# A change to a kernel

A Trainium2 kernel in raw Bass. Each change is traced through the code before it is run; then its result is given, and at the end why.

## The inputs

From the reference program:

~~~python
D_MODEL = 1024
BATCH = 1
SEQ = 512
DEPTH = 1
GDN_HEADS = 8
GDN_DK = 128
GDN_DV = 128
SSD_HEADS = 16
SSD_HEADDIM = 64
SSD_GROUPS = 2
SSD_STATE = 128
CONV_K = 4
CHUNK = 64
D_FF = 2816
FFN_CONV_K = 3
EPS = 1e-6
GDN_QK = GDN_HEADS * GDN_DK
GDN_V = GDN_HEADS * GDN_DV
SSD_D = SSD_HEADS * SSD_HEADDIM
SSD_BC = SSD_GROUPS * SSD_STATE
SSD_HPG = SSD_HEADS // SSD_GROUPS
MIX_WIDTH = GDN_V + SSD_D
GDN_CONV_CH = 2 * GDN_QK + GDN_V
SSD_CONV_CH = SSD_D + 2 * SSD_BC
IN_SPLITS = (GDN_QK, GDN_QK, GDN_V, GDN_V, GDN_HEADS, GDN_HEADS,
             SSD_D, SSD_D, SSD_BC, SSD_BC, SSD_HEADS)
D_IN_PROJ = sum(IN_SPLITS)
DEPTH_2 = 2
Q_BLOCK = 128
NORM_EPS = 1e-6
SB_HEADS = 8
SB_HEAD_DIM = 64
SB_WIDTH = SB_HEADS * SB_HEAD_DIM
POOL_WINDOWS = (2, 4, 8, 16)
POOL_GROUPS = len(POOL_WINDOWS)
POOL_WIDTH = D_MODEL - SB_WIDTH
POOL_GROUP_DIM = POOL_WIDTH // POOL_GROUPS
EVEN_IN_WIDTH = 3 * SB_WIDTH + POOL_WIDTH
EVEN_MIX_WIDTH = SB_WIDTH + POOL_WIDTH
GLA_HEADS = 4
def setup_inputs(seed=0):
    out = dict(first_inputs(seed))
    for name, value in second_inputs(seed + 1).items():
        if name != "x":
            out[name + "_2"] = value
    return out
def setup_inputs(seed=0):
    import zlib
    import numpy as np
    out = dict(_drawn_inputs(seed))
    spreads = {}
    factors = {'ffn_conv_b': 2.775,
     'mix_norm_even_2': 5.283,
     'sb_q_gain_2': 8.0,
     'sb_k_gain_2': 8.0,
     'mix_norm_odd_2': 4.386,
     'gla_b_a_2': 26.933,
     'gla_o_gain_2': 23.639,
     'ffn_norm_2': 4.37,
     'ffn_conv_b_2': 8.0}
    for name, (base, spread) in spreads.items():
        noise = np.random.default_rng([zlib.crc32(name.encode()), seed]).standard_normal(out[name].shape)
        drawn = base * np.exp(spread * noise) if base else spread * noise
        out[name] = __import__('jax').numpy.asarray(drawn.astype(out[name].dtype))
    for name, factor in factors.items():
        out[name] = (out[name] * factor).astype(out[name].dtype)
    return out
~~~

## The kernel

This version passes the check below. Parts that the changes do not touch are left out, as marked.

~~~python
from contextlib import ExitStack
import numpy as np
import concourse.bass as bass
from concourse import mybir
F32 = mybir.dt.float32
F32R = mybir.dt.float32r
ALU = mybir.AluOpType
ACT = mybir.ActivationFunctionType
P = 128
S = 512
D = 1024
KD = D // P
F = 2816
KF = F // P
HALF = KF // 2
TILE = 4 * S
LINE = 128
RAW = 4
SPLIT = 2
# ... lines 20 to 22 left out
class Columns:
    def __init__(self):
        self.start, self.n = {}, 0
    def add(self, name, n):
# ... lines 27 to 37 left out
def program(nc, x_in, w8, w11, par_in, cst_in, small_in, out, plan):
    cols = columns()
    ctx = ExitStack()
    with ctx:
# ... lines 42 to 46 left out
        X = fixed("X", [P, KD * S])
        base_h = top[0]
        HH = fixed("HH", [P, KD * S], F32R)
        HL = fixed("HL", [P, KD * S], F32R)
        Y = nc.alloc_sbuf_tensor_at("Y", [P, KD * S], F32, offset=base_h)
        raw = [fixed(f"raw{j}", [P, HALF * P]) for j in range(RAW)]
        whi = [fixed(f"whi{j}", [P, HALF * P], F32R) for j in range(SPLIT)]
        wlo = [fixed(f"wlo{j}", [P, HALF * P], F32R) for j in range(SPLIT)]
        par = fixed("par", [P, cols.n])
        cst = fixed("cst", [P, 15 * P])
        small = fixed("small", [P, small_in.shape[1]])
        FREE = (top[0] + LINE - 1) // LINE * LINE
        TMP = (nc.sbuf_usable_end - 6 * TILE) // LINE * LINE
        def place(name, n, offset, dt=F32):
            assert offset >= FREE and offset + 4 * n <= nc.sbuf_usable_end, name
            return nc.alloc_sbuf_tensor_at(name, [P, n], dt, offset=offset)
        ident, ones, upper, lower, halves = (cst[:, k * P:(k + 1) * P] for k in range(5))
        neg_lower, neg_ones, hidden = (cst[:, k * P:(k + 1) * P] for k in range(12, 15))
        level = [cst[:, (5 + k) * P:(6 + k) * P] for k in range(7)]
        def col(name, k=0, n=1):
            c = cols.start[name] + k
            return par[:, c:c + n]
        def dcol(name, k):
            return par[:, bass.ds(k + cols.start[name], 1)]
        def tile(t, k):
            return t[:, k * S:(k + 1) * S]
        def dtile(t, k):
            return t[:, bass.ds(k * S, S)]
        sq = [place(f"sq{j}", S, TMP + j * TILE) for j in range(2)]
        hn = [place(f"hn{j}", S, TMP + (2 + j) * TILE) for j in range(2)]
        ln = place("ln", S, TMP + 4 * TILE)
        rs = place("rs", S, TMP + 5 * TILE)
# ... lines 79 to 87 left out
        acc = [ctx.enter_context(nc.psum_tensor(f"acc{j}", [P, S], F32)) for j in range(2)]
        bank = [ctx.enter_context(nc.psum_tensor(f"bank{j}", [P, S], F32)) for j in range(2, 8)]
        ss = bank[0]
# ... lines 91 to 95 left out
        params_in, small_loaded, x_loaded = sem("params_in"), sem("small_loaded"), [sem(f"x_loaded{j}") for j in range(KD // 2)]
        raw_in = [sem(f"raw_in{j}") for j in range(RAW)]
        w_hi_ready, w_lo_ready = sem("w_hi_ready"), sem("w_lo_ready")
        unit_done = sem("unit_done")
        acc_read = sem("acc_read")
        sq_ready, sq_summed, rms_ready = sem("sq_ready"), sem("sq_summed"), sem("rms_ready")
        sq_added = sem("sq_added")
        hn_ready, hh_ready, h_ready = sem("hn_ready"), sem("hh_ready"), sem("h_ready")
        tap_ready, conv_step = sem("tap_ready"), sem("conv_step")
        silu_ready, prod_ready, fh_ready, f_ready = (sem(n) for n in ("silu_ready", "prod_ready", "fh_ready", "f_ready"))
        scaled = sem("scaled")
# ... lines 107 to 112 stand in the diff
            kt = src.shape[2] // P
            def group(n0, u0, size, i):
                for j in range(size):
                    u, unit = u0 + j, n0 + j if i is None else i * RAW + (n0 + j)
                    if u >= RAW:
                        sp.wait_ge(w_lo_ready, at(u - RAW + 1, i, RAW))
                    sp.dma_start(raw[u % RAW][:, 0:kt * P],
                                 src[bass.ds(unit, 1), :, :].rearrange("a p c -> p (a c)")
                                 ).then_inc(raw_in[u % RAW], 16)
            head = count % RAW + (RAW if u0 == 0 else 0)
            group(n0, u0, head, None)
            with sp.Fori(0, (count - head) // RAW) as i:
                group(n0 + head, u0 + head, RAW, i)
# ... lines 126 to 132 stand in the diff
            hi, lo = (whi[u % SPLIT], wlo[u % SPLIT]) if first is None else first
            dve.wait_ge(w_hi_ready, at(u + 1, i, per))
            nc.vector.tensor_tensor(lo[:, 0:kt * P], raw[u % RAW][:, 0:kt * P],
                                    hi[:, 0:kt * P].bitcast(F32), ALU.subtract).then_inc(w_lo_ready, 1)
        def last_splits(split, eng, u, j, kt, nxt):
            if nxt is None:
# ... lines 139 to 151 left out
        def fan(pe, c, hi, lo, ready, after=None):
            u0, n = c["u"], c["fan"]
            w = [c["first"][j] if j < 2 else (whi[(u0 + j) % SPLIT], wlo[(u0 + j) % SPLIT]) for j in range(n)]
            pe.wait_ge(w_lo_ready, u0 + n)
            for k in range(KD):
                pe.wait_ge(ready[0], ready[1] + k + 1)
                for j in range(n):
# ... lines 159 to 162 left out
                    if k == KD - 1:
                        last.then_inc(unit_done, 1)
                if after and k in after:
                    after[k]()
        def multiply(pe, u, t, i, per, per_t, kt, hi, lo, start=True, stop=True, ready=None, part=None, c=None):
            w, a, m = u % SPLIT, acc[t % 2], None
            if c and u - c["u"] < len(c["spare"]) + 2:
                m = u - c["u"]
                a = accum(c, m)
            if not part:
                pe.wait_ge(w_lo_ready, at(u + 1, i, per))
                if m is not None:
                    pe.wait_ge(acc_read, c["t"])
                elif start and t >= 2:
                    pe.wait_ge(acc_read, at(t - 1, i, per_t))
            for k in range(kt) if part is None else range(kt * part // 4, kt * (part + 1) // 4):
                if ready:
                    pe.wait_ge(ready[0], ready[1] + k + 1)
                wh, wl = whi[w][:, k * P:(k + 1) * P], wlo[w][:, k * P:(k + 1) * P]
                nc.tensor.matmul(a[:, :], wh, tile(hi, k), start=start and k == 0, stop=False)
                nc.tensor.matmul(a[:, :], wh, tile(lo, k), start=False, stop=False)
# ... lines 184 to 222 stand in the diff
                act.wait_ge(*made(k))
                nc.scalar.activation(tile(HH, k), tile(X, k), ACT.Copy, scale=col(gain[0], gain[1] + k)).then_inc(hh_ready, 1)
                nc.scalar.activation(tile(squares, k), tile(X, k), ACT.Square).then_inc(sq_ready, 1)
            next_splits(split_hi, act, c["next"])
            rms_act(act, c["ssum"] + KD - POOLED + 1, c["rms"], D)
        def ahead_act(act, c, gain, made, k):
            act.wait_ge(*made(k))
            nc.scalar.activation(tile(HH, k), tile(X, k), ACT.Copy, scale=col(gain[0], gain[1] + k)).then_inc(hh_ready, 1)
            square(act, c, tile(X, k), k, sq, hn[0])
        def square(act, c, src, k, buffers, total):
            if k >= 3:
                act.wait_ge(sq_added, c["add"] + k - 2)
            nc.scalar.activation((buffers[k % 2] if k else total)[:, :], src, ACT.Square).then_inc(sq_ready, 1)
        def squares_pool(pool, c, buffers, total):
            for k in range(1, KD - 1):
                pool.wait_ge(sq_ready, c["sq"] + k + 1)
                if k > 1:
                    pool.wait_ge(sq_added, c["add"] + k - 1)
                nc.gpsimd.tensor_tensor(total[:, :], total[:, :], buffers[k % 2][:, :], ALU.add).then_inc(sq_added, 1)
        def squares_pe(pe, c, total):
            pe.wait_ge(sq_added, c["add"] + KD - 2)
            nc.tensor.matmul(ss[:, :], ones, total[:, :], start=True, stop=False).then_inc(sq_summed, 1)
        def last_square_pe(pe, c, buffers):
            pe.wait_ge(sq_ready, c["sq"] + KD)
            nc.tensor.matmul(ss[:, :], ones, buffers[(KD - 1) % 2][:, :], start=False, stop=True).then_inc(sq_summed, 1)
# ... lines 248 to 252 left out
        def later_low(dve, c, gain, k):
            dve.wait_ge(hh_ready, c["hh"] + k + 1)
            nc.vector.scalar_tensor_tensor(out=tile(HL, k), in0=tile(X, k), scalar=col(gain[0], gain[1] + k),
                                           in1=tile(HH, k).bitcast(F32), op0=ALU.mult,
                                           op1=ALU.subtract).then_inc(h_ready, 1)
        def later_pool(pool, c):
            for k in range(1, POOLED):
                pool.wait_ge(sq_ready, c["sq"] + k + 1)
                if k > 1:
                    pool.wait_ge(sq_added, c["add"] + k - 1)
                nc.gpsimd.tensor_tensor(tile(squares, 0), tile(squares, 0), tile(squares, k), ALU.add).then_inc(sq_added, 1)
        def later_pe(pe, c, k0=POOLED, k1=KD):
            for k in range(k0, k1):
                pe.wait_ge(sq_ready, c["sq"] + k + 1)
                nc.tensor.matmul(ss[:, :], ones, tile(squares, k), start=k == POOLED, stop=False).then_inc(sq_summed, 1)
            if k1 < KD:
                return
            pe.wait_ge(sq_added, c["add"] + POOLED - 1)
            nc.tensor.matmul(ss[:, :], ones, tile(squares, 0), start=False, stop=True).then_inc(sq_summed, 1)
# ... lines 272 to 277 left out
        def norm_pool(pool, c, hi=HH, lo=HL):
            for k in range(KD):
                pool.wait_ge(hh_ready, c["hh"] + k + 1)
                nc.gpsimd.tensor_tensor(tile(lo, k), hn[k % 2][:, :], tile(hi, k).bitcast(F32),
                                        ALU.subtract).then_inc(h_ready, 1)
# ... lines 283 to 306 left out
        def up_act(act, c):
            u0, t0, p0 = c["u"], c["t"], c["pair"]
            def body(g, i):
                def n(base, per):
                    return at(base + per * g, i, per)
                for j in range(4):
# ... lines 313 to 325 left out
                    if j % 2:
# ... lines 327 to 329 left out
                        pair = n(j // 2, 2)
# ... lines 331 to 354 left out
        def up_pool(pool, c):
            t0, p0 = c["t"], c["pair"]
            def body(g, i):
                def n(base, per):
                    return at(base + per * g, i, per)
                for b in range(2):
# ... lines 361 to 365 left out
                    pair = n(b, 2)
# ... lines 367 to 386 left out
        def back_pe(pe, c, kt, units, hi, lo, ready, square=False, first=None):
            u0, t0 = c["u"], c["t"]
            per = 4 // units
            def body(g, i):
                for j in range(4):
                    h = j % units
                    multiply(pe, u0 + 4 * g + j, t0 + per * g + j // units, i, 4, per, kt,
# ... lines 394 to 396 left out
                             ready=(ready[0], ready[1] + h * kt) if g == 0 and j < units else None)
# ... lines 398 to 445 left out
        GH, GC, CH = 4, 8, 64
# ... lines 447 to 532 left out
        def gla_dve(dve, c):
            u0, t0 = c["u"], c["t"]
            def lo(j):
# ... lines 536 to 612 left out
        def gla_pe(pe, c):
# ... lines 614 to 655 left out
            for n in range(GC):
                mult(R0 + n)
                if n % 2 == 0:
# ... lines 659 to 662 left out
                    for h in range(GH):
                        for m in range(2):
                            lo = CH * m
# ... lines 666 to 801 left out
        def sb_dve(dve, c):
            u0, t0 = c["u"], c["t"]
            def lo(j):
# ... lines 805 to 825 left out
            def normed(m):
# ... lines 827 to 830 left out
                gain = sb_qgain[:, 0:1] if m % 2 == 0 else col("sb_gain", 1)
# ... lines 832 to 896 left out
        def sb_pool(pool, c):
            step = 0
            for g in range(4):
                src, win = tile(sb_xb, g), tile(sb_win, g % 2)
                pool.wait_ge(acc_read, c["t"] + 4 + g + 1)
                for d in range(g + 1):
# ... lines 903 to 909 left out
                    src, step = dst, step + 2
# ... lines 911 to 925 left out
        def sb_pe(pe, c):
# ... lines 927 to 941 left out
            def scores(i):
# ... lines 943 to 945 left out
                for n in range(0, 8, 2):
# ... lines 947 to 955 left out
                    for b in SCORED[n:n + 2]:
                        nc.tensor.matmul(z_of(b)[:, 0:P], ident_r, hidden_r, start=False, stop=True,
                                         skip_group_check=True).then_inc(b_z, 1)
            def sums(i, blocks):
                for b in blocks:
# ... lines 961 to 964 left out
                    for jb in range(kb, 4):
# ... lines 966 to 968 left out
                        else:
                            m = neg_lower_r if jb == kb else neg_ones_r
                            for part, table in ((sb_r, HI_AT), (sb_r, SP_AT)):
                                nc.tensor.matmul(z_of(b, jb), m, of_block(part, table, (j, jb)), start=False, stop=False,
                                                 skip_group_check=True)
# ... lines 974 to 1027 left out
        NC, NH = S // P, 8
# ... lines 1029 to 1035 left out
        DL = place("DL", 8 * S, FREE + 32 * TILE, F32R)
        DH = place("DH", 8 * S, FREE + 40 * TILE, F32R)
# ... lines 1038 to 1044 left out
        l_tab, l_arg, l_soft = (place("l_" + n, S, FREE + k * TILE) for k, n in enumerate(("tab", "arg", "soft")))
        def chunk(t, k):
            return t[:, k * P:(k + 1) * P]
# ... lines 1048 to 1054 left out
            v = table[:, base:base + NC * cols_].rearrange("p (c n) -> p c n", c=NC)
            return v[:, :, h:h + 1].to_broadcast([P, NC, P])
        def head_col(table, k, h):
# ... lines 1058 to 1066 stand in the diff
            nc.scalar.activation(l_soft[:, 0:128], l_arg[:, 0:128], ACT.Abs).then_inc(a_steps, 1)
            act.wait_ge(a_steps, 2)
            nc.scalar.activation(l_soft[:, 0:128], l_soft[:, 0:128], ACT.Exp, scale=-1.0).then_inc(a_steps, 1)
            act.wait_ge(a_steps, 3)
            nc.scalar.activation(l_soft[:, 0:128], l_soft[:, 0:128], ACT.Ln, bias=1.0).then_inc(a_steps, 1)
        def beta_act(act):
            act.wait_ge(a_dve, 3)
# ... lines 1074 to 1087 stand in the diff
                                    col("rows", 0, 24).unsqueeze(1).to_broadcast([P, NC, 24]), ALU.add).then_inc(a_dve, 1)
        def softplus_dve(dve):
            dve.wait_ge(a_steps, 4)
            dve.wait_ge(a_dve, 2)
            nc.vector.scalar_tensor_tensor(out=t_soft[:, :], in0=l_arg[:, 0:128], scalar=0.0, in1=l_soft[:, 0:128],
                                           op0=ALU.max, op1=ALU.add).then_inc(a_dve, 1)
# ... lines 1094 to 1102 left out
                                           in1=t_beta[:, :].rearrange("p (c n) -> p c n", c=NC),
                                           op0=ALU.mult, op1=ALU.mult).then_inc(a_dve, 1)
# ... lines 1105 to 1112 stand in the diff
                nc.tensor.matmul(bank[1][:, 96 * k:96 * k + 96], m, t_ld[:, :], start=True, stop=True).then_inc(a_pe, 1)
        def at_tile(name, k, n=1):
            return place(name, n * S, FREE + k * TILE)
        c_tap, c_step, c_silu = sem("l_tap_ready"), sem("l_conv_step"), sem("l_silu_ready")
        def tap_act(act, c, cv):
            nc.scalar.activation(cv.out, acc[(c["t"] + cv.unit) % 2][:, :], ACT.Identity, scale=par[:, cv.col + 3:cv.col + 4],
                                 bias=par[:, cv.col + 4:cv.col + 5]).then_inc(c_tap, 1)
        def tap_dve(dve, c, cv, b):
            a, o = acc[(c["t"] + cv.unit) % 2], cv.out
# ... lines 1122 to 1125 left out
            nc.vector.scalar_tensor_tensor(out=o[:, b:S], in0=a[:, 0:S - b], scalar=par[:, cv.col + 3 - b:cv.col + 4 - b],
                                           in1=o[:, b:S], op0=ALU.mult, op1=ALU.add
                                           ).then_inc(acc_read if b == 3 else c_step, 1)
# ... lines 1129 to 1176 left out
        def prep_act(act, c):
            u0, t0 = c["u"], c["t"]
            def rms(p, i):
# ... lines 1180 to 1183 left out
                nc.scalar.activation(l_rs[k][:, :], bank[k][:, :], ACT.Ln, bias=col("eps")).then_inc(s_step, 1)
                act.wait_ge(s_step, 8 * p + i + 3)
# ... lines 1186 to 1192 stand in the diff
                p = h - 1
                act.wait_ge(unit_done, u0 + 2 * h + 1)
# ... lines 1195 to 1201 stand in the diff
                    act.wait_ge(acc_read, t0 + 2 * p + n + 1)
                    nc.scalar.activation(conv[p % 2][:, :], conv[p % 2][:, :], ACT.Silu).then_inc(s_step, 1)
                for k, conv in enumerate((conv_q, conv_k)):
# ... lines 1205 to 1207 left out
                    nc.scalar.activation(l_sq[k][:, :], conv[p % 2][:, :], ACT.Square).then_inc(s_sq, 1)
                act.wait_ge(unit_done, u0 + 2 * h + 2)
# ... lines 1210 to 1243 left out
        def inverse_dve(dve, batch, j0, j1):
# ... lines 1245 to 1250 left out
            for j in range(j0, j1):
# ... lines 1252 to 1258 left out
                nc.vector.tensor_tensor(x[:, j + 1:32, 0:j + 1], x[:, j + 1:32, 0:j + 1], t, ALU.subtract).then_inc(c_inv, 1)
            if j1 == 31:
                dve.wait_ge(c_inv, base + 62)
                nc.vector.tensor_copy(a, x.rearrange("p i j -> p j i")).then_inc(c_inv, 1)
# ... lines 1263 to 1279 stand in the diff
                    decayed_dve(dve, p - 1)
                if (h, 0) in INVERSE_A:
# ... lines 1282 to 1284 left out
                split_lo(dve, u0 + 3 + 2 * h, None, 0, KD)
# ... lines 1286 to 1295 left out
        def decays_pool(pool, h):
            if h:
                pool.wait_ge(p_prod, 3 * (h - 1) + GCB)
# ... lines 1299 to 1304 stand in the diff
                pool.wait_ge(s_e, p + 1)
                if p:
# ... lines 1307 to 1317 left out
        def four(out, lhs, rhs):
            for k in range(NC):
                last = nc.tensor.matmul(chunk(out, k), chunk(lhs, k), rhs if rhs is upper else chunk(rhs, k), start=True, stop=True)
# ... lines 1321 to 1326 left out
            pe.wait_ge(c_n, 2 * p + 2)
            four(bank[4], tile(KN, p), l_qn).then_inc(p_prod, 1)
# ... lines 1329 to 1349 stand in the diff
                four(bank[2], l_gb, upper).then_inc(p_prod, 1)
                unit(2 + 2 * h, 2)
                unit(2 + 2 * h, 3)
                if h < NH:
                    products(pe, p)
        def yt_act(act, h, l):
# ... lines 1356 to 1362 left out
            nc.scalar.activation(l_yt[:, :], bank[4][:, :], ACT.Copy).then_inc(s_yt, 1)
        def z_act(act, c, h):
            act.wait_ge(unit_done, c["u"] + 18 + 2 * h + 1)
# ... lines 1366 to 1371 left out
            nc.scalar.activation(l_z[h % 2][:, :], acc[(c["t"] + 18 + 2 * h) % 2][:, :], ACT.Silu).then_inc(acc_read, 1)
        def v_act(act, c, h):
            act.wait_ge(acc_read, c["t"] + 17 + 2 * h + 1)
            nc.scalar.activation(conv_v[:, :], conv_v[:, :], ACT.Silu).then_inc(s_v, 1)
        def s_act(act, c, j):
            act.wait_ge(acc_read, c["t"] + 33 + j + 1)
            nc.scalar.activation(tile(conv_out, j), tile(conv_out, j), ACT.Silu).then_inc(c_silu, 1)
        def o_rms_act(act, h):
            act.wait_ge(p_osum, h + 1)
            nc.scalar.activation(l_ors[:, :], bank[3][:, :], ACT.Ln, scale=1.0 / P, bias=col("eps")).then_inc(s_oln, 1)
            act.wait_ge(s_oln, h + 1)
            nc.scalar.activation(l_ors[:, :], l_ors[:, :], ACT.Exp, scale=-0.5).then_inc(s_ors, 1)
        def heads_act(act, c):
            u0 = c["u"]
            def vn(h, k):
# ... lines 1387 to 1389 left out
                nc.scalar.activation(l_vn[k % 2], bank[0][:, P:2 * P], ACT.Copy).then_inc(s_vn, 1)
# ... lines 1391 to 1395 left out
            for h in range(NH):
                act.wait_ge(unit_done, u0 + 19 + 2 * h + 1)
# ... lines 1398 to 1560 left out
        def heads_pe(pe, c):
            def unit(n, part):
                multiply(pe, c["u"] + n, c["t"] + n, None, 0, 0, KD, HH, HL, part=part)
# ... lines 1564 to 1615 left out
            def outputs(h, k):
# ... lines 1617 to 1624 left out
                if k < NC - 1:
                    nc.tensor.matmul(bank[0][:, 2 * P:3 * P], chunk(l_kd, k), l_vn[k % 2], start=True, stop=True).then_inc(p_s, 1)
# ... lines 1627 to 1640 left out
            for h in range(NH):
# ... lines 1642 to 1663 left out
                unit(b, 1)
                new_values(h, 3)
                unit(b, 2)
# ... lines 1667 to 1670 left out
                unit(b, 3)
                pe.wait_ge(s_sqo, h + 1)
                if more:
                    pe.wait_ge(c_vb, h + 2)
# ... lines 1675 to 1681 stand in the diff
                sp.dma_start(dram_head(a_dram, h), tile(AM, h).rearrange("p (c n) -> p c n", c=NC)).then_inc(a_stored, 16)
                sp.wait_ge(a_stored, 16 * (h + 1))
# ... lines 1684 to 1701 left out
            def load_x(h):
                if h:
                    sp.wait_ge(p_xyt, 2 * h)
# ... lines 1705 to 1716 stand in the diff
                        for h in range(NH):
                            sp.dma_start(dram_head(t, h), l_inv[:, 0:S].rearrange("p (c n) -> p c n", c=NC)).then_inc(z_filled, 16)
# ... lines 1719 to 1750 left out
        d_e, d_sq, d_ln, d_rs, d_zs = (sem("ssd_" + n) for n in ("exp_ready", "sq_ready", "ln_ready", "rs_ready", "z_silu"))
# ... lines 1752 to 2053 left out
        def mix_act(act, c):
            log_exp(act)
            for m, (k, h) in enumerate(MIX):
                u = c["u"] + m
                act.wait_ge(unit_done, u + 1)
# ... lines 2059 to 2066 left out
        def mix_dve(dve, c):
            for m, (k, h) in enumerate(MIX):
                u = c["u"] + m
                if h:
                    dve.wait_ge(unit_done, u + 1)
                    dve.wait_ge(sq_ready, c["sq"] + k + 1)
                    nc.vector.tensor_copy(tile(Y1, k), mix_acc(c, k)[:, :]).then_inc(acc_read, 1)
# ... lines 2074 to 2079 left out
        def mix_pe(pe, c):
            for m, (k, h) in enumerate(MIX):
                u, w, a = c["u"] + m, (c["u"] + m) % SPLIT, mix_acc(c, k)
                pe.wait_ge(w_lo_ready, u + 1)
                if h == 0 and k not in (2, 3):
                    pe.wait_ge(acc_read, c["t"] + k - 1)
                hi, lo = ((DH, DL), (HH, HL))[h]
                for j in range(KD):
                    if m in (0, 4):
                        pe.wait_ge(h_ready, c["h"] - 2 * KD + h * KD + j + 1)
                    wh, wl = whi[w][:, j * P:(j + 1) * P], wlo[w][:, j * P:(j + 1) * P]
                    nc.tensor.matmul(a[:, :], wh, tile(hi, j), start=h == 0 and j == 0, stop=False)
                    nc.tensor.matmul(a[:, :], wh, tile(lo, j), start=False, stop=False)
                    last = nc.tensor.matmul(a[:, :], wl, tile(hi, j), start=False, stop=h == 1 and j == KD - 1)
                last.then_inc(unit_done, 1)
# ... lines 2095 to 2099 left out
        def load_mix(sp, c):
            for m, (k, h) in enumerate(MIX):
                u = c["u"] + m
                sp.wait_ge(w_lo_ready, u - RAW + 1)
# ... lines 2104 to 2115 stand in the diff
        def l1_pool(pool, c):
            prep_pool(pool, c)
            heads_pool(pool, c)
            ssd_pool(pool, c)
        def l1_pe(pe, c):
            prep_pe(pe, c)
            heads_pe(pe, c)
# ... lines 2123 to 2129 stand in the diff
        AHEAD = (("sq", KD), ("ssum", 2), ("add", KD - 2), ("rms", 1), ("hh", KD), ("h", KD))
        for at_, (kind, arg) in enumerate(plan):
            c = dict(n)
            if kind in SPARE:
                at0 = 8 * FIRST[plan[at_ - 2]]
                c["fan"] = 3 if plan[at_ - 1][0] == "post" else 2
                c["spare"], c["first"] = [bank[b] for b in SPARE[kind]], first_weights[at0]
                stages[-2][2]["next_first"] = first_weights[at0]
# ... lines 2138 to 2144 stand in the diff
                stages[-2][2]["norms"] = (c, arg, made)
                c["ahead"] = True
                for key, more in AHEAD:
                    n[key] += more
                n["norm"] = c
            elif kind == "post":
                for key, more in (("rms", 1), ("hn", KD), ("x", KD)):
                    n[key] += more
                made = lambda k, x0=c["x"]: (x_ready, x0 + k + 1)
                later = dict(n)
                later["ahead"] = False
# ... lines 2156 to 2180 left out
            elif kind == "project":
                stages.append((kind, arg, c, at_ == len(plan) - 1))
                for key, more in (("u", KD), ("t", KD), ("w8", KD)):
                    n[key] += more
                made = lambda k, t0=c["t"]: (acc_read, t0 + k + 1)
            elif kind == "down":
                stages.append((kind, arg, c, at_ == len(plan) - 1))
                for key, more in (("u", 2 * KD), ("t", KD), ("w11", 2 * KD)) + ((("sq", KD), ("ssum", 2), ("add", KD - 2)) if arg else ()):
                    n[key] += more
                made = lambda k, t0=c["t"]: (acc_read, t0 + k + 1)
# ... lines 2191 to 2200 stand in the diff
                if kind == "up":
                    load_units(sp, w8, c["w8"], c["u"], 2 * KF)
                if kind == "gla":
                    load_units(sp, w8, c["w8"], c["u"], 25)
# ... lines 2205 to 2209 left out
                if kind == "sb":
                    load_units(sp, w8, c["w8"], c["u"], 16)
                if kind == "project":
                    load_units(sp, w8, c["w8"], c["u"], KD)
                if kind == "down":
                    load_units(sp, w11, c["w11"], c["u"], 2 * KD)
            for k in range(KD):
                sp.wait_ge(*made(k))
                sp.dma_start(out[:, k * S:(k + 1) * S], tile(X, k)).then_inc(out_stored, 16)
# ... lines 2219 to 2225 stand in the diff
                elif kind == "later":
                    tail_act(act, c, arg, more)
                elif kind == "post":
                    post_act(act, c, more[1], arg[1], more[2])
# ... lines 2230 to 2239 left out
                elif kind == "project":
                    back_act(act, c, KD, 1, None if more else KD, None, c.get("norms"))
                elif kind == "down":
# ... lines 2243 to 2254 stand in the diff
                    next_splits(split_lo, dve, c["next"])
                elif kind == "post":
                    post_dve(dve, c, more[0], arg[0], more[1], arg[1])
# ... lines 2258 to 2269 left out
                elif kind == "down":
                    back_dve(dve, c, HALF, 2, None if more else KD, Y if arg else None, c.get("norms") and c["norms"][:2])
# ... lines 2272 to 2280 stand in the diff
                elif kind == "down" and arg:
                    squares_pool(pool, c, sq, hn[0])
# ... lines 2283 to 2289 left out
                    gla_pool(pool, c)
                elif kind == "up":
# ... lines 2292 to 2301 stand in the diff
                    l1_pe(pe, c)
                elif kind == "project1":
# ... lines 2304 to 2308 left out
                elif kind == "project":
                    back_pe(pe, c, KD, 1, *((PH, PL) if arg == "HH" else (MH, ML)), (h_ready, c["h"] - KD))
# ... lines 2311 to 2336 left out
def kernel(**a):
# ... lines 2338 to 2345 left out
    cols = columns()
    par = np.zeros((P, cols.n), np.float32)
# ... lines 2348 to 2371 left out
    first = [np.concatenate([b_a, a_a, dt_s, np.zeros((D, P - 32), np.float32)], axis=1)]
# ... lines 2373 to 2380 left out
    w8 = [np.concatenate(first, axis=1), a["w_out"], pairs(a["w_up"]), np.concatenate(even, axis=1), even_out,
# ... lines 2382 to 2394 left out
~~~

## The check

Each version is built for the chip and then run in the instruction-level simulator with its race detector on. The run must end, and the outputs must be finite and agree with the reference within bounds. A version can fail by a data race, a semaphore race, a deadlock, NaN or inf, wrong values, a read of memory that it has not written, or a refusal by the build. The simulator fills memory that was never written with NaN and refuses most reads of bytes that still belong to an earlier tile.

## Change 1, to the kernel above

~~~diff
--- before.py
+++ after.py
@@ -107,6 +107,8 @@
         x_ready = sem("x_ready")
         ln_ready = sem("ln_ready")
         out_stored = sem("out_stored")
+        NORM_COLUMNS, ALL_PARAMS = 9, 16 * 9
+        assert cols.start["eps"] == 0 and cols.start["g_pre_mix"] == 1
         def log_exp(act):
             nc.scalar.preload_act_table_set("natural_log_exp_and_others")
         def load_units(sp, src, n0, u0, count):
@@ -126,7 +128,7 @@
         def split_hi(act, u, i, per, kt, first=None, behind=SPLIT):
             hi = whi[u % SPLIT] if first is None else first[0]
             act.wait_ge(raw_in[u % RAW], at(16 * (u // RAW + 1), i, 16 * per // RAW))
-            if u >= SPLIT and first is None:
+            if u >= behind and first is None:
                 act.wait_ge(unit_done, at(u - behind + 1, i, per))
             nc.scalar.activation(hi[:, 0:kt * P], raw[u % RAW][:, 0:kt * P], ACT.Copy).then_inc(w_hi_ready, 1)
         def split_lo(dve, u, i, per, kt, first=None, behind=SPLIT):
@@ -184,39 +186,53 @@
                 last = nc.tensor.matmul(a[:, :], wl, tile(hi, k), start=False, stop=stop and k == kt - 1)
             if part in (None, 3):
                 last.then_inc(unit_done, 1)
-        def sums_act(act, c, src, made, n):
-            for k in range(n):
-                act.wait_ge(*made(k))
-                if k >= 2:
-                    act.wait_ge(sq_summed, c["ssum"] + k - 1)
-                nc.scalar.activation(sq[k % 2][:, :], tile(src, k), ACT.Square).then_inc(sq_ready, 1)
         def rms_act(act, summed, r, width):
             act.wait_ge(sq_summed, summed)
             nc.scalar.activation(ln[:, :], ss[:, :], ACT.Ln, scale=1.0 / width, bias=col("eps")).then_inc(ln_ready, 1)
             act.wait_ge(ln_ready, r + 1)
             nc.scalar.activation(rs[:, :], ln[:, :], ACT.Exp, scale=-0.5).then_inc(rms_ready, 1)
-        def sums_pe(pe, c, n):
-            for k in range(n):
-                pe.wait_ge(sq_ready, c["sq"] + k + 1)
-                nc.tensor.matmul(ss[:, :], ones, sq[k % 2][:, :], start=k == 0,
-                                 stop=k == n - 1).then_inc(sq_summed, 1)
+        def norm_pe(pe, c):
+            pe.wait_ge(params_in, 32)
+            pe.wait_ge(sq_added, c["add"] + KD - 1)
+            nc.tensor.matmul(ss[:, :], ones, hn[0][:, :], start=True, stop=True).then_inc(sq_summed, 1)
+        NARROW = 32
+        early = [tuple(place(f"early_{n}{j}", KD * P, FREE + (24 + 4 * j + 2 * m) * TILE, F32R)
+                       for m, n in enumerate(("hi", "lo"))) for j in range(2)]
+        tab_w = place("tab_w", KD * NARROW, FREE + 17 * TILE)
+        normed_x = place("normed_x", KD * S, FREE + 40 * TILE)
+        fold = place("fold", NARROW, FREE + 16 * TILE)
         def norm_act(act, c, made):
-            log_exp(act)
-            sums_act(act, c, X, made, KD)
-            split_hi(act, 0, None, 0, KD)
-            rms_act(act, c["ssum"] + KD, c["rms"], D)
+            for k in range(KD):
+                act.wait_ge(*made(k))
+                square(act, c, tile(X, k), k, sq, hn[0])
+            split_hi(act, 0, None, 0, KD, early[0])
+            act.wait_ge(params_in, 32)
+            rms_act(act, c["ssum"] + 1, c["rms"], D)
+            split_hi(act, 1, None, 0, KD, early[1])
             for k in range(KD):
                 act.wait_ge(hn_ready, c["hn"] + k + 1)
-                nc.scalar.activation(tile(HH, k), hn[k % 2][:, :], ACT.Copy).then_inc(hh_ready, 1)
-            split_hi(act, 1, None, 0, KD)
-        def scaled_dve(dve, c, src, gain, used, u0):
+                nc.scalar.activation(tile(HH, k), tile(normed_x, k), ACT.Copy).then_inc(hh_ready, 1)
+            split_hi(act, 2, None, 0, KD, None, 2 * SPLIT)
+        def norm_dve(dve, c, gain):
+            for k in range(1, KD):
+                dve.wait_ge(sq_ready, c["sq"] + k + 1)
+                if k > 1:
+                    dve.wait_ge(sq_added, c["add"] + k - 1)
+                nc.vector.tensor_tensor(hn[0][:, :], hn[0][:, :], sq[k % 2][:, :], ALU.add).then_inc(sq_added, 1)
+            split_lo(dve, 0, None, 0, KD, early[0])
+            dve.wait_ge(params_in, 32)
             dve.wait_ge(rms_ready, c["rms"] + 1)
-            for k in range(KD):
-                if k >= 2:
-                    dve.wait_ge(used, u0 + k - 1)
-                last = nc.vector.scalar_tensor_tensor(out=hn[k % 2][:, :], in0=tile(src, k),
-                                                      scalar=col(gain[0], gain[1] + k), in1=rs[:, :],
-                                                      op0=ALU.mult, op1=ALU.mult).then_inc(hn_ready, 1)
+            for k in range(KD + 1):
+                if k < KD:
+                    nc.vector.scalar_tensor_tensor(out=tile(normed_x, k), in0=tile(X, k), scalar=col(gain[0], gain[1] + k),
+                                                   in1=rs[:, :], op0=ALU.mult, op1=ALU.mult).then_inc(hn_ready, 1)
+                if k == 1:
+                    split_lo(dve, 1, None, 0, KD, early[1])
+                if k:
+                    dve.wait_ge(hh_ready, c["hh"] + k)
+                    nc.vector.tensor_tensor(tile(HL, k - 1), tile(normed_x, k - 1), tile(HH, k - 1).bitcast(F32),
+                                            ALU.subtract).then_inc(h_ready, 1)
+            split_lo(dve, 2, None, 0, KD)
         POOLED = 4
         def later_act(act, c, gain, made):
             for k in range(KD):
@@ -1058,9 +1074,8 @@
             return table[:, k + h:k + h + 1]
         a_steps, a_pe, a_dve = sem("tables_act"), sem("tables_pe"), sem("tables_dve")
         def tables_in_act(act, c):
-            act.wait_ge(unit_done, c["u"] + 1)
-            split_hi(act, c["u"] + 2, None, 0, KD)
-            nc.scalar.activation(l_tab[0:32, :], acc[c["t"] % 2][0:32, :], ACT.Copy).then_inc(acc_read, 1)
+            act.wait_ge(a_pe, 1)
+            nc.scalar.activation(l_tab[:, :], bank[5][:, :], ACT.Copy).then_inc(acc_read, 1)
         def tables_act(act):
             nc.scalar.activation(t_neg[:, :], col("rows", 24, 24), ACT.Exp).then_inc(a_steps, 1)
             act.wait_ge(a_dve, 2)
@@ -1074,14 +1089,14 @@
             beta = t_beta[:, :].rearrange("p (c n) -> p c n", c=NC)
             nc.scalar.activation(beta, by_chunk(t_soft)[:, :, 0:8], ACT.Exp, scale=-1.0).then_inc(a_steps, 1)
         def sums_exp_act(act):
-            act.wait_ge(a_pe, 4)
+            act.wait_ge(a_pe, 5)
             nc.scalar.activation(t_exp[:, :], bank[1][:, 0:288], ACT.Exp).then_inc(a_steps, 1)
             sums = bank[1][:, 0:96].rearrange("p (c n) -> p c n", c=NC)[:, :, 0:8]
             for table, sign in ((t_sum, 1.0), (t_negsum, -1.0)):
                 nc.scalar.activation(table[:, :].rearrange("p (c n) -> p c n", c=NC), sums, ACT.Copy,
                                      scale=sign).then_inc(a_steps, 1)
         def tables_dve(dve):
-            dve.wait_ge(a_pe, 1)
+            dve.wait_ge(a_pe, 2)
             arg, ps = l_arg[:, 0:128].rearrange("p (c n) -> p c n", c=NC), bank[0][:, 0:128].rearrange("p (c n) -> p c n", c=NC)
             nc.vector.tensor_scalar(arg[:, :, 0:8], ps[:, :, 0:8], -1.0, None, ALU.mult).then_inc(a_dve, 1)
             nc.vector.tensor_tensor(arg[:, :, 8:32], ps[:, :, 8:32],
@@ -1105,8 +1120,26 @@
         def tables_pe(pe, c):
             pe.wait_ge(acc_read, c["t"] + 1)
             for k in range(NC):
-                last = nc.tensor.transpose(bank[0][:, 32 * k:32 * k + 32], chunk(l_tab, k)[0:32, :], ident[0:32, 0:32])
+                last = nc.tensor.matmul(bank[0][:, 32 * k:32 * k + 32], chunk(l_tab, k), fold[:, :], start=True, stop=True)
             last.then_inc(a_pe, 1)
+        def begin_pe(pe, c):
+            pe.wait_ge(w_lo_ready, 2)
+            for k in range(KD):
+                pe.wait_ge(h_ready, c["h"] - KD + k + 1)
+                if k == KD - 1:
+                    pe.wait_ge(params_in, ALL_PARAMS)
+                    for j in range(KD):
+                        g = j % 4
+                        last = nc.tensor.matmul(bank[5][NARROW * g:NARROW * (g + 1), :], tab_w[:, NARROW * j:NARROW * (j + 1)],
+                                                tile(normed_x, j), start=j < 4, stop=j >= 4, skip_group_check=True)
+                    last.then_inc(a_pe, 1)
+                for m in range(2):
+                    a, (wh, wl) = acc[(c["t"] + 1 + m) % 2], (x[:, k * P:(k + 1) * P] for x in early[m])
+                    nc.tensor.matmul(a[:, :], wh, tile(HH, k), start=k == 0, stop=False)
+                    nc.tensor.matmul(a[:, :], wh, tile(HL, k), start=False, stop=False)
+                    last = nc.tensor.matmul(a[:, :], wl, tile(HH, k), start=False, stop=k == KD - 1)
+                    if k == KD - 1:
+                        last.then_inc(unit_done, 1)
         def chunk_sums_pe(pe):
             pe.wait_ge(a_dve, 4)
             for k, m in enumerate((upper, ones, lower)):
@@ -1186,7 +1219,7 @@
                 nc.scalar.activation(l_rs[k][:, :], l_rs[k][:, :], ACT.Exp, scale=-0.5).then_inc(s_rs, 1)
             act.wait_ge(unit_done, u0 + 2)
             tap_act(act, c, q_conv(0))
-            split_hi(act, u0 + 3, None, 0, KD)
+            split_hi(act, u0 + 4, None, 0, KD, None, 2 * SPLIT)
             tables_act(act)
             beta_act(act)
             for h in range(1, NH + 1):
@@ -1195,7 +1228,8 @@
                 if p >= 2:
                     act.wait_ge(c_n, 2 * p - 2)
                 tap_act(act, c, k_conv(p))
-                split_hi(act, u0 + 2 + 2 * h, None, 0, KD)
+                if h > 1:
+                    split_hi(act, u0 + 2 + 2 * h, None, 0, KD)
                 if p == 0:
                     sums_exp_act(act)
                 for k, (conv, n) in enumerate(((conv_q, 1), (conv_k, 2))):
@@ -1263,17 +1297,17 @@
         INVERSE_A = {(5, 1): (0, 4), (6, 0): (4, 8), (6, 1): (8, 12), (7, 0): (12, 15), (7, 1): (15, 19), (8, 0): (19, 31)}
         def prep_dve(dve, c):
             u0 = c["u"]
-            split_lo(dve, u0 + 2, None, 0, KD)
             tables_dve(dve)
             for b in (1, 2, 3):
                 tap_dve(dve, c, q_conv(0), b)
-            split_lo(dve, u0 + 3, None, 0, KD)
+            split_lo(dve, u0 + 4, None, 0, KD)
             softplus_dve(dve)
             for h in range(1, NH + 1):
                 p = h - 1
                 for b in (1, 2, 3):
                     tap_dve(dve, c, k_conv(p), b)
-                split_lo(dve, u0 + 2 + 2 * h, None, 0, KD)
+                if h > 1:
+                    split_lo(dve, u0 + 2 + 2 * h, None, 0, KD)
                 if p == 0:
                     beta_exp_dve(dve)
                 else:
@@ -1299,6 +1333,7 @@
             nc.gpsimd.tensor_tensor(by_chunk(l_gb), head_of(t_ld, 24, 0, h), each_chunk(ones), ALU.mult).then_inc(g_gb, 1)
         def prep_pool(pool, c):
             nc.gpsimd.memset(l_inv[:, :], 0.0).then_inc(g_zero, 1)
+            pool.wait_ge(params_in, ALL_PARAMS)
             pool.wait_ge(a_dve, 4)
             decays_pool(pool, 0)
             for p in range(NH):
@@ -1329,21 +1364,22 @@
         def prep_pe(pe, c):
             def unit(n, part=None):
                 multiply(pe, c["u"] + n, c["t"] + n, None, 0, 0, KD, HH, HL, part=part)
-            multiply(pe, c["u"], c["t"], None, 0, 0, KD, HH, HL, ready=(h_ready, c["h"] - KD))
-            unit(1)
+            begin_pe(pe, c)
             tables_pe(pe, c)
-            unit(2)
-            chunk_sums_pe(pe)
             for h in range(1, NH + 1):
                 p = h - 1
                 unit(1 + 2 * h)
                 if p == 0:
+                    chunk_sums_pe(pe)
+                    unit(2 + 2 * h, 0)
+                    unit(2 + 2 * h, 1)
                     pe.wait_ge(a_steps, 8)
                 for k in range(2):
                     pe.wait_ge(s_sq, 2 * p + k + 1)
                     nc.tensor.matmul(bank[k][:, :], ones, l_sq[k][:, :], start=True, stop=True).then_inc(p_sum, 1)
-                unit(2 + 2 * h, 0)
-                unit(2 + 2 * h, 1)
+                if p:
+                    unit(2 + 2 * h, 0)
+                    unit(2 + 2 * h, 1)
                 pe.wait_ge(g_gb, p + 1)
                 if p:
                     pe.wait_ge(s_egb, p)
@@ -1675,7 +1711,7 @@
                 nc.tensor.matmul(bank[3][:, :], ones, l_t[:, :], start=True, stop=True).then_inc(p_osum, 1)
             multiply(pe, c["u"] + 36, c["t"] + 36, None, 0, 0, KD, HH, HL)
         def load_l1(sp, c):
-            place_of = [0] + [4 * h + j for h in range(NH) for j in (1, 2)] + [3, 4, 7] + [
+            place_of = [4 * h + j for h in range(NH) for j in (1, 2)] + [3, 4, 7] + [
                 4 * h + j for k in range(NH - 2) for h, j in ((k + 1, 4), (k + 2, 3))] + [4 * (NH - 1) + 4] + list(range(33, 53))
             def store_a(h):
                 sp.wait_ge(c_a, h + 1)
@@ -1705,12 +1741,21 @@
                 else:
                     sp.wait_ge(c_n, 2 * NH)
                 sp.dma_start(l_x[:, :].rearrange("p (c n) -> p c n", c=NC), dram_head(x_dram, h)).then_inc(x_in_, 16)
-            for n, k in enumerate(place_of):
+            for n, k in enumerate(place_of, 1):
                 u = c["u"] + n
                 if u >= RAW:
                     sp.wait_ge(w_lo_ready, u - RAW + 1)
                 sp.dma_start(raw[u % RAW][:, 0:KD * P], w8[c["w8"] + k:c["w8"] + k + 1, :, :].rearrange(
                     "a p c -> p (a c)")).then_inc(raw_in[u % RAW], 16)
+                if n == 4:
+                    sp.wait_ge(params_in, 32)
+                    sp.dma_start(par[:, NORM_COLUMNS:], par_in[:, NORM_COLUMNS:]).then_inc(params_in, 16)
+                    sp.dma_start(cst[:, 2 * P:], cst_in[:, 2 * P:]).then_inc(params_in, 16)
+                    for g in range(4):
+                        sp.dma_start(fold[NARROW * g:NARROW * (g + 1), :], cst_in[0:NARROW, 0:NARROW]).then_inc(params_in, 16)
+                    sp.dma_start(tab_w[:, :].rearrange("p (k n) -> p k n", n=NARROW),
+                                 w8[c["w8"]:c["w8"] + 1, :, :].rearrange("a p (k n) -> p (a k) n", n=P)[:, :, 0:NARROW]
+                                 ).then_inc(params_in, 16)
                 if n == 6:
                     sp.wait_ge(g_zero, 1)
                     for t in (x_dram, xt_dram):
@@ -2104,12 +2149,13 @@
                 sp.dma_start(raw[u % RAW][:, 0:KD * P], w8[c["w8"] + 2 * k + h:c["w8"] + 2 * k + h + 1, :, :].rearrange(
                     "a p c -> p (a c)")).then_inc(raw_in[u % RAW], 16)
         def l1_act(act, c):
-            log_exp(act)
+            act.wait_ge(params_in, ALL_PARAMS)
             tables_in_act(act, c)
             prep_act(act, c)
             heads_act(act, c)
             ssd_act(act, c)
         def l1_dve(dve, c):
+            dve.wait_ge(params_in, ALL_PARAMS)
             prep_dve(dve, c)
             heads_dve(dve, c)
             ssd_dve(dve, c)
@@ -2123,7 +2169,7 @@
             ssd_pe(pe, c)
         SPARE = {"up": (1, 2, 3, 4, 5), "sb": (2, 3, 4, 5), "gla": (4, 5, 2, 3)}
         FIRST = {("project1", None): 1, ("down", True): 0, ("project", "MH"): 2, ("down", False): 0, ("project", "HH"): 0}
-        n = dict(next_first=None, u=0, t=0, sq=0, rms=0, hn=0, h=0, ffn=0, pair=0, scaled=0, ssum=0, add=0, hh=0, tap=0, conv=0, x=0, w8=0, w11=0)
+        n = dict(next_first=None, u=-1, t=0, sq=0, rms=0, hn=0, h=0, ffn=0, pair=0, scaled=0, ssum=0, add=0, hh=0, tap=0, conv=0, x=0, w8=0, w11=0)
         made = lambda k: (x_loaded[k // 2], 16)
         stages = []
         LATER = (("sq", KD), ("ssum", KD - POOLED + 1), ("add", POOLED - 1), ("rms", 1), ("hh", KD), ("h", KD))
@@ -2138,7 +2184,7 @@
                 n["norm"]["next"] = c
             if kind == "norm":
                 stages.append((kind, arg, c, made))
-                for key, more in (("sq", KD), ("ssum", KD), ("rms", 1), ("hn", KD), ("hh", KD), ("h", KD)):
+                for key, more in (("sq", KD), ("ssum", 1), ("add", KD - 1), ("rms", 1), ("hn", KD), ("hh", KD), ("h", KD)):
                     n[key] += more
             elif kind == "later":
                 stages.append((kind, arg, c, made))
@@ -2191,10 +2237,10 @@
         block = ctx.enter_context(nc.Block())
         @block.sync
         def _(sp):
-            sp.dma_start(cst[:, :], cst_in).then_inc(params_in, 16)
-            sp.dma_start(par[:, :], par_in).then_inc(params_in, 16)
             for k in range(0, KD, 2):
                 sp.dma_start(X[:, k * S:(k + 2) * S], x_in[:, k * S:(k + 2) * S]).then_inc(x_loaded[k // 2], 16)
+            sp.dma_start(cst[:, 0:2 * P], cst_in[:, 0:2 * P]).then_inc(params_in, 16)
+            sp.dma_start(par[:, 0:NORM_COLUMNS], par_in[:, 0:NORM_COLUMNS]).then_inc(params_in, 16)
             if plan[1][0] != "l1":
                 sp.dma_start(small[:, :], small_in).then_inc(small_loaded, 16)
             for kind, arg, c, _ in stages:
@@ -2219,7 +2265,7 @@
             sp.wait_ge(out_stored, 16 * KD)
         @block.scalar
         def _(act):
-            act.wait_ge(params_in, 32)
+            log_exp(act)
             for kind, arg, c, more in stages:
                 if kind == "norm":
                     norm_act(act, c, more)
@@ -2243,12 +2289,9 @@
                     back_act(act, c, HALF, 2, None if more else KD, Y if arg else None, c.get("norms"))
         @block.vector
         def _(dve):
-            dve.wait_ge(params_in, 32)
-            split_lo(dve, 0, None, 0, KD)
             for kind, arg, c, more in stages:
                 if kind == "norm":
-                    scaled_dve(dve, c, X, arg, h_ready, c["h"])
-                    split_lo(dve, 1, None, 0, KD)
+                    norm_dve(dve, c, arg)
                 elif kind == "later":
                     later_low(dve, c, arg, KD - 1)
                     last_splits(split_lo, dve, c["next"]["u"] + 1, 3, KD, c["next"]["first"])
@@ -2272,9 +2315,7 @@
         @block.gpsimd
         def _(pool):
             for kind, arg, c, more in stages:
-                if kind == "norm":
-                    norm_pool(pool, c)
-                elif kind == "later":
+                if kind == "later":
                     squares_pool(pool, c, sq, hn[0])
                 elif kind == "project1":
                     squares_pool(pool, c, sq1, total1)
@@ -2292,10 +2333,9 @@
                     up_pool(pool, c)
         @block.tensor
         def _(pe):
-            pe.wait_ge(params_in, 32)
             for kind, arg, c, more in stages:
                 if kind == "norm":
-                    sums_pe(pe, c, KD)
+                    norm_pe(pe, c)
                 elif kind == "up":
                     up_pe(pe, c)
                 elif kind == "l1":
~~~

### Trace

1. Hunks in order.
- Constants 9 and 144, plus asserts on `eps` and `g_pre_mix`.
- `split_hi`: guard becomes `u >= behind`.
- Norm rewritten: `early` (FREE+24 to 32 tiles), `tab_w` (17), `normed_x` (40 to 48), `fold` (16), `sq`, `hn[0]`, `HH`, `HL`; `sums_act`, `sums_pe` and `scaled_dve` go.
- Tables: `bank[5]` to `l_tab`; `a_pe` waits become 1, 2, 5; `tables_pe` uses `fold`; `begin_pe` is new.
- Prep loops on ACT, DVE, Pool, PE; `load_l1` drops place 0 and adds seven DMAs on `params_in`.
- `u=-1`; the norm adds `ssum` 1 and `add` 7; parameter waits move into the stages.

2. `params_in`. SP first issues `cst[:, 0:2 * P]` and `par[:, 0:NORM_COLUMNS]`: 32. At n == 4 it runs `sp.wait_ge(params_in, 32)`, then par rest, cst rest, four folds, `tab_w`: 7 × 16 = 112, total 144 = `16 * 9`. Can the later DMAs fill a wait for 32? They are issued only after 32 has been reached, and 32 and 144 are the full counts, as the Trainium skill's DMA page requires. The wait at n == 4 needs nothing from compute: u = 0..3 skip the `u >= RAW` wait.

3. Early parameter readers. `ones` is cst columns 128 to 255, in the first load; `norm_pe` waits 32. `col("eps")` is column 0 and the gains are 1 to 8; ACT and DVE both wait 32 first. ACT, DVE, Pool and PE wait 144 before the l1 columns: `begin_pe` does so at k = 7, ahead of `upper` and `lower`. Columns() itself is left out; the asserts state the layout assumed.

4. Sum of squares. ACT k=0 writes `hn[0]`, k=1 `sq[1]`, k=2 `sq[0]`; k=3 waits `sq_added` 1, which is the add that read `sq[1]`; k=7 waits 5, the add of k=5. DVE k=1 waits `sq_ready` 2; k=7 waits 8 and its own `sq_added` 6, so the in-place read after write is fenced. PE waits 7, and `ssum` is then 1, matching `c["ssum"] + 1`. The counters advance by 8, 1 and 7, as issued.

5. Norm loop. ACT order: squares, split 0, rms, split 1, eight HH copies, split 2. DVE order: adds, lo 0, normed 0, normed 1, lo 1, HL 0, normed 2, HL 1, to HL 7, lo 2. Could ACT and DVE block each other? lo 1 waits `w_hi_ready` 2, issued by ACT after rms without needing `hn_ready`. HL 0 waits `hh_ready` 1, which needs `hn_ready` 1 from normed 0, already issued. At k=7, normed 7 precedes HL 6; HL 7 waits `hh_ready` 8. No cycle.
DVE rereads `normed_x` tile k-1: `hh_ready` k follows ACT's wait on `hn_ready` k, so the write has landed. X is covered through ACT's `x_loaded` waits and the rms chain.

6. Weight slots. u=0 and 1 use `early`; u=2 takes `whi[0]` with `behind` 4, no wait; u=3 (`u0 + 4`) takes `whi[1]`, no wait. Both are first uses. DVE lo order is 0, 1, 2, 3, then `u0 + 3 + 2 * h` = 4 at h=1, and 5 from `u0 + 2 + 2 * h` at h=2. For u=5 `split_hi` waits `unit_done` 4, the end of u=3, the previous `whi[1]` user. The ACT split of u=4 sits in left-out lines. The count remains consecutive, so `w_lo_ready` u+1 keeps its meaning. raw: u=4 waits `w_lo_ready` 1, the last reader of `raw[0]`.

7. `begin_pe`. m=0 goes to `acc[1]`, m=1 to `acc[0]`, matching local units 1 and 2. At k=7, j=0..3 start quadrants 0 to 3 of `bank[5]`, j=4..7 add to them. The PSUM page says a start clears bits per bank and written quadrant, so the four groups do not disturb one another; all share row group 128, and the tiling rule allows column tiles in one bank. Start partition 96 is among the legal positions. Operands are F32 on both sides, with K = 128, M = 32, N = 512. `normed_x` 0..7 is complete by `h_ready` 8.

8. Table arithmetic. `tab_w` column block j is inputs 128j + p by 32 outputs: `(k n) -> p (a k) n`, first 32 columns, exactly `b_a, a_a, dt_s`. Quadrant g sums j = g and g+4. `fold` stacks four 32×32 identities, so the second matmul sums the four partials and gives tokens by 32 in `bank[0]` columns 32k. The four single matmuls have disjoint columns, and clearing bits leaves earlier data alone. `bank[0]` is also `ss`: its Ln read precedes `rms_ready`, hence `h_ready`, hence PE.

9. `a_pe`: begin 1, tables 2, chunk sums 3, 4, 5. `tables_in_act` waits 1, `tables_dve` 2, `sums_exp_act` 5. Matmuls complete in program order, so increment 1 covers every quadrant.

10. `acc_read`. `tables_pe` waits 1. Could DVE's q tap supply it instead of ACT's copy? DVE begins with `a_pe` 2, which PE raises only after that wait. So the order is fixed. Unit 3 (t=3, `acc[1]`) waits 2, the q0 tap; unit 4 waits 3, the k0 tap.

11. Deadlock in the moved PE block. PE: unit 3, chunk sums, unit 4 parts 0 and 1, `a_steps` 8, sums of squares. Unit 3 needs lo of u=2 (the norm) and q0's taps, which need ACT's `tap_act` at `unit_done` 1. Chunk sums need `a_dve` 4; its increments lie partly in left-out lines near `softplus_dve`, which needs `a_steps` 4 from `tables_act`. Unit 4 needs lo of u=3, issued before softplus, and k0's tap, issued by ACT after `unit_done` `u0 + 3` = 2 and before `sums_exp_act`. That step then needs `a_pe` 5, already ahead of unit 4 on PE. `a_steps` runs 4, 5, 8. ACT's later `unit_done` `u0 + 4` = 3 is unit 3. No loop closes.

12. SP at n == 6 waits `g_zero`, raised by the memset placed before Pool's parameter wait. The pairing of n with place is unchanged by `enumerate(place_of, 1)`, so the left-out store conditions keep their positions.

13. Later stages. 53 loads become 52 with the base at -1, so local indices and done counts still match (local 18 is u=17, done count 18). Rings use `u % SPLIT` and `u % RAW` on both sides.

14. Address sharing. `normed_x` covers `DH`, whose writers are left out, as is `l_inv`'s offset; Pool's memset now has no norm work ahead of it. `early` ends at 32, where `DL` begins. `l_tab` to `l_soft` hold tiles 0 to 2. Near the end, `normed_x` might meet `sq[0]`, but every `sq` read precedes `rms_ready`. Whether a left-out prep tile shares 16, 17 or 24 to 32 cannot be seen. The removed helpers have no printed caller left.

15. Weighing: every printed count, wait and slot closes. The riskiest new access is PE's read of `tab_w`, `fold` and `normed_x`; `pe.wait_ge(params_in, ALL_PARAMS)` with the `h_ready` wait closes it. What remains is a race through an unprinted placement, `l_inv` above all. The forecast is a pass.

Verdict before the run: it passes the check (chance of passing: 75 in 100).

### Result

The version passed the check. It also gave the right result on a Trainium2 chip.

## Why change 1 passed

A near version read memory that it had not written, or went out of bounds:

~~~text
RuntimeError: Attempt to read data for psum tensor bank7 (id: 8) accessed memory that's partially uninitialized
~~~

From that version to this one (the hunks that bear on the fault; 11 others are left out):

~~~diff
--- before.py
+++ after.py
@@ -1082,5 +1075,5 @@
         a_steps, a_pe, a_dve = sem("tables_act"), sem("tables_pe"), sem("tables_dve")
         def tables_in_act(act, c):
-            act.wait_ge(unit_done, c["u"] + 1)
+            act.wait_ge(a_pe, 1)
             nc.scalar.activation(l_tab[:, :], bank[5][:, :], ACT.Copy).then_inc(acc_read, 1)
         def tables_act(act):
@@ -1131,16 +1124,14 @@
             last.then_inc(a_pe, 1)
         def begin_pe(pe, c):
-            pe.wait_ge(w_lo_ready, 3)
+            pe.wait_ge(w_lo_ready, 2)
             for k in range(KD):
                 pe.wait_ge(h_ready, c["h"] - KD + k + 1)
                 if k == KD - 1:
-                    for j in range(0, KD, 4):
-                        for w, x in ((whi, HH), (whi, HL), (wlo, HH)):
-                            for g in range(4):
-                                last = nc.tensor.matmul(bank[5][0:NARROW, :],
-                                                        w[0][:, (j + g) * P:(j + g) * P + NARROW], tile(x, j + g),
-                                                        start=j == 0 and w is whi and x is HH,
-                                                        stop=j > 0 and w is wlo, skip_group_check=True)
-                    last.then_inc(unit_done, 1)
+                    pe.wait_ge(params_in, ALL_PARAMS)
+                    for j in range(KD):
+                        g = j % 4
+                        last = nc.tensor.matmul(bank[5][NARROW * g:NARROW * (g + 1), :], tab_w[:, NARROW * j:NARROW * (j + 1)],
+                                                tile(normed_x, j), start=j < 4, stop=j >= 4, skip_group_check=True)
+                    last.then_inc(a_pe, 1)
                 for m in range(2):
                     a, (wh, wl) = acc[(c["t"] + 1 + m) % 2], (x[:, k * P:(k + 1) * P] for x in early[m])
~~~

Why it holds: the easiest place to break was `tables_in_act`, which reads every partition, `nc.scalar.activation(l_tab[:, :], bank[5][:, :], ACT.Copy)`. The bytes must all have been written first. `begin_pe` does that with `bank[5][NARROW * g:NARROW * (g + 1), :]` and `g = j % 4`: starts 0, 32, 64 and 96, each 32 partitions by 512 columns, opened by `start=j < 4` and added to by j = 4 to 7. `last.then_inc(a_pe, 1)` on the last matmul releases the read. `fold` then sums the four partial results.

The near version wrote `bank[5][0:NARROW, :]` for every g, so partitions 32 to 127 stayed unwritten while the same read took all 128. `bank` counts from `range(2, 8)`, so `bank[5]` is the `bank7` of the message, "partially uninitialized". The message names the tensor; that the read is this ACT copy is very likely, being the first full read of `bank[5]` printed.

The rule comes from the message and the check: no read of memory never written. The PSUM page adds that a start clears bits only in the quadrants written, so the four groups do not disturb one another. On a chip, the near version's `fold` would add whatever PSUM held there: wrong values likely, not run.

The trace in hindsight. Step 7 decided it, with step 9: it placed j = 0 to 3 in quadrants 0 to 3 of `bank[5]`, the coverage that the near version lacked, and tied the full read to `a_pe` 1. Step 15 named PE's read of `tab_w`, `fold` and `normed_x` as the riskiest new access instead.

Step 11 could not close `a_dve` 4 from the printed lines, and said so. Two increments are printed in `tables_dve` and one in `softplus_dve`; a further one, on `op0=ALU.mult, op1=ALU.mult).then_inc(a_dve, 1)`, closes an operation on `t_beta`, while the write of `t_ld`, which `chunk_sums_pe` reads after `a_dve` 4, is not printed. The run, which ended without a deadlock, bears out its conclusion.

Steps 3, 6, 11, 12 and 14 rested partly on left-out lines. The result settles the doubts over `l_inv`, tiles 16, 17 and 24 to 32, and `DH` for this run.

To carry over. When a matmul's output is spread over PSUM quadrants and a later copy reads the whole bank, add up the partitions that the slices write and compare them with those that the copy reads.
